# A change to a kernel

A Trainium2 kernel in Tile for eight cores. Each change is traced through the code before it is run; then its result is given, and at the end why.

## The inputs

From the reference program:

~~~python
D_MODEL = 1024
BATCH = 1
SEQ = 256
DEPTH = 1
DEC_BATCH = 1
DEC_SEQ = 512
PAST_LEN = 128
GRID_W = 64
MIX_WIDTH = D_MODEL
NA_HEADS = 8
NA_HEAD_DIM = 64
NA_WIDTH = NA_HEADS * NA_HEAD_DIM
NA_ROWS = 8
NA_COLS = 16
RET_HEADS = 4
RET_HEAD_DIM = 128
RET_WIDTH = RET_HEADS * RET_HEAD_DIM
RET_CHUNK = 128
ROPE_BASE = 10000.0
IN_COLS = 3 * NA_WIDTH + 4 * RET_WIDTH
PEER_HEADS = 8
PEER_QDIM = 256
PEER_HALF = PEER_QDIM // 2
N_KEYS = 128
N_EXPERTS = N_KEYS * N_KEYS
PEER_TOPK = 16
PEER_BLOCK = 128
EPS = 1e-6
kernel_name = 'hymba_na_retnet_peer_encoder'
_drawn_inputs = setup_float32
def setup_float32(seed: int = 0) -> dict:
    key = jax.random.key(0)
    ks = jax.random.split(key, 16)
    f32 = jnp.float32
    base = 1.0 - 2.0 ** (-5.0 - jnp.arange(RET_HEADS, dtype=f32))
    logit = jnp.log(base) - jnp.log1p(-base)
    return {
        'x_prompt': jax.random.normal(ks[0], (BATCH, SEQ, D_MODEL), f32),
        'x_sample': jax.random.normal(ks[1], (DEC_BATCH, DEC_SEQ, D_MODEL), f32),
        'norm1_g': 1.0 + 0.02 * jax.random.normal(ks[2], (DEPTH, D_MODEL), f32),
        'w_in': jax.random.normal(ks[3], (DEPTH, D_MODEL, IN_COLS), f32) * D_MODEL ** -0.5,
        'na_rpb': 0.1 * jax.random.normal(ks[4], (DEPTH, NA_HEADS, 2 * NA_ROWS - 1, 2 * NA_COLS - 1), f32),
        'ret_decay_fwd': logit[None, :] + 0.1 * jax.random.normal(ks[5], (DEPTH, RET_HEADS), f32),
        'ret_decay_bwd': logit[None, :] + 0.1 * jax.random.normal(ks[6], (DEPTH, RET_HEADS), f32),
        'ret_norm_g': 1.0 + 0.02 * jax.random.normal(ks[7], (DEPTH, RET_WIDTH), f32),
        'w_out': jax.random.normal(ks[8], (DEPTH, MIX_WIDTH, D_MODEL), f32) * MIX_WIDTH ** -0.5,
        'norm2_g': 1.0 + 0.02 * jax.random.normal(ks[9], (DEPTH, D_MODEL), f32),
        'peer_w_q': jax.random.normal(ks[10], (DEPTH, D_MODEL, PEER_HEADS * PEER_QDIM), f32) * D_MODEL ** -0.5,
        'peer_sub_keys': jax.random.normal(ks[11], (DEPTH, PEER_HEADS, 2, N_KEYS, PEER_HALF), f32) * PEER_HALF ** -0.5,
        'peer_u': jax.random.normal(ks[12], (DEPTH, N_EXPERTS, D_MODEL), f32) * D_MODEL ** -0.5,
        'peer_v': 0.5 * jax.random.normal(ks[13], (DEPTH, N_EXPERTS, D_MODEL), f32),
        'final_g': 1.0 + 0.02 * jax.random.normal(ks[14], (D_MODEL,), f32),
    }
def setup_float32(seed=0):
    import zlib
    import numpy as np
    out = dict(_drawn_inputs(seed))
    spreads = {}
    factors = {}
    for name, (base, spread) in spreads.items():
        noise = np.random.default_rng([zlib.crc32(name.encode()), seed]).standard_normal(out[name].shape)
        drawn = base * np.exp(spread * noise) if base else spread * noise
        out[name] = __import__('jax').numpy.asarray(drawn.astype(out[name].dtype))
    for name, factor in factors.items():
        out[name] = (out[name] * factor).astype(out[name].dtype)
    return out
def setup_inputs():
    return {k: jnp.asarray(v).astype(jnp.bfloat16) for k, v in setup_float32(0).items()}
~~~

## The kernel

This version passes the check below. Parts that the changes do not touch are left out, as marked.

~~~python
import math
import numpy as np
import concourse.bass as bass
from concourse import mybir
BF = mybir.dt.bfloat16
H = mybir.dt.float16
F32 = mybir.dt.float32
I16 = mybir.dt.int16
I32 = mybir.dt.int32
ACT = mybir.ActivationFunctionType
ALU = mybir.AluOpType
AX = mybir.AxisListType
GROUPS = [list(range(8))]
EPS = 1e-6
NEG = -30000.0
def input_shard_spec():
    chip = ("core_a", "core_b", "hbm")
    return {"peer_u": (None, chip, None), "peer_v": (None, chip, None)}
def _consts():
    inv = 1.0 / (10000.0 ** (np.arange(0, 128, 2, dtype=np.float64) / 128.0))
    pos = np.arange(512, dtype=np.float64)
    ang = np.concatenate([inv, inv])[:, None] * pos[None, :]
    cos = np.cos(ang)
    sin = np.sin(ang)
    sin[64:] *= -1.0
    rotq, diff = [], []
    p = np.arange(128)
    for par in range(2):
        qp = np.concatenate([32 * r + 16 * par + np.arange(16) for r in range(8)])
        qs = np.concatenate([64 * r + 32 * par + np.arange(32) for r in range(8)])
        idx = np.concatenate([qp, qs])
        rotq.append(np.concatenate([cos[:, idx], sin[:, idx]], axis=1))
        ms = np.arange(14) - 6
        ds = (64 * ms[:, None] + np.arange(32)[None, :] + 32 * par).reshape(-1)
        mp = np.arange(12) - 4
        dp = (32 * mp[:, None] + np.arange(16)[None, :] + 16 * par).reshape(-1)
        d = np.concatenate([ds, dp])[None, :] - p[:, None]
        diff.append(np.concatenate([np.maximum(d, 0), np.maximum(-d, 0)], axis=1))
    c = np.arange(64)
    cs = np.clip(c - 8, 0, 48)
    inside = (c[None, :] >= cs[:, None]) & (c[None, :] < cs[:, None] + 16)
    mask = np.where(inside, 0.0, NEG)
    mask = np.concatenate([mask, mask], axis=0)
    main = np.concatenate(
        [np.eye(128), np.tile(np.arange(128.0)[None, :], (128, 1)), mask, cos, sin], axis=1
    )
    return (
        main.astype(np.float16),
        np.stack(rotq).astype(np.float16),
        np.stack(diff).astype(np.int16),
        np.eye(128, dtype=np.float32),
        np.tile(np.arange(128, dtype=np.int32)[None, :], (128, 1)),
        np.tile(np.repeat(np.arange(128), 8).astype(np.float16)[None, :], (128, 1)),
    )
def kernel(tc, ins, outs):
    nc = tc.nc
    c_main, c_rotq, c_diff, c_id32, c_iota, c_iota8 = _consts()
    d_main = nc.inline_tensor(c_main, name="c_main")
    d_rotq = nc.inline_tensor(c_rotq, name="c_rotq")
    d_diff = nc.inline_tensor(c_diff, name="c_diff")
    d_id32 = nc.inline_tensor(c_id32, name="c_id32")
    d_iota8 = nc.inline_tensor(c_iota8, name="c_iota8")
    d_iota = nc.inline_tensor(c_iota, name="c_iota")
    pid = nc.partition_id()
    head = pid // 2
    par = pid % 2
    xp, xs = ins["x_prompt"][0], ins["x_sample"][0]
    w_in = ins["w_in"][0].rearrange("(k p) c -> p k c", p=128)
    with (
        tc.sbuf_pool(name="keep", bufs=1) as keep,
        tc.psum_pool(name="psa", bufs=4) as psa,
        tc.psum_pool(name="psb", bufs=4) as psb,
    ):
        cm = keep.tile([128, 1344], H, name="cm")
        ident = cm[:, 0:128]
        iota = cm[:, 128:256]
        id32 = keep.tile([128, 128], F32, name="id32")
        iota32 = keep.tile([128, 128], I32, name="iota32")
        ut = keep.tile([128, 8, 2048], BF, name="ut", tag="ut")
        wq = keep.tile([128, 8, 2048], BF, name="wq", tag="wq")
        keysT = keep.tile([128, 2048], BF, name="keysT")
        fgb = keep.tile([96, 1024], BF, name="fgb")
        x2 = keep.tile([96, 1024], F32, name="x2")
        h2T = keep.tile([128, 8, 96], H, name="h2T")
        h2all = keep.tile([128, 8, 768], H, name="h2all", tag="h2all")
        mhalf = keep.tile([128, 8], F32, name="mhalf")
        nc.gpsimd.memset(mhalf[:], -0.5)
        def rsqrt(out, in_, n, scale):
            m = in_.shape[1]
            t = keep.tile([128, 8], F32, name="rs_t", tag="rs_t", bufs=4)
            nc.vector.tensor_scalar(t[0:n, 0:m], in_, scale, EPS, ALU.mult, ALU.add)
            nc.gpsimd.tensor_tensor(out, t[0:n, 0:m], mhalf[0:n, 0:m], ALU.pow)
        def warm(rhs, lhsT, n):
            jp = psb.tile([128, 512], F32, name="jp", tag="b")
            for _ in range(n):
                nc.tensor.matmul(jp[0 : lhsT.shape[1], 0 : rhs.shape[1]], lhsT, rhs, start=True, stop=True)
        def after(ld, trig, why):
            tc.add_manual_dep(
                ld.ins,
                trig.ins.name,
                mybir.DependencyInfo(mybir.DependencyClass.Sync, mybir.DependencyReason.DATA),
                reason=why,
            )
        with tc.sbuf_pool(name="early", bufs=1) as ea:
            tab = ea.tile([128, 1], F32, name="tab")
            nc.scalar.activation(tab[:], mhalf[:, 0:1], ACT.Tanh)
            xo = ea.tile([96, 1024], BF, name="xo")
            nc.sync.dma_start(out=xo[0:32, :], in_=xp[bass.ds(pid * 32, 32), :])
            nc.scalar.dma_start(out=xo[32:96, :], in_=xs[bass.ds(pid * 64, 64), :])
            g1b = ea.tile([96, 1024], BF, name="g1b")
            nc.sync.dma_start(out=g1b[:], in_=ins["norm1_g"][0:1, :].partition_broadcast(96))
            rp = ea.tile([15, 128], BF, name="rp")
            nc.vector.memset(rp[:], 0.0)
            nc.gpsimd.dma_start(out=rp[:, 48:79], in_=ins["na_rpb"][0, bass.ds(pid, 1)].rearrange("a r c -> (a r) c"))
            nc.sync.dma_start(out=cm[:], in_=d_main[:, :])
            dec = ea.tile([128, 2], BF, name="dec")
            nc.gpsimd.dma_start(out=dec[:, 0:1], in_=ins["ret_decay_fwd"][0:1, bass.ds(head, 1)].partition_broadcast(128))
            nc.gpsimd.dma_start(out=dec[:, 1:2], in_=ins["ret_decay_bwd"][0:1, bass.ds(head, 1)].partition_broadcast(128))
            ng = ea.tile([128, 1], BF, name="ng")
            nc.gpsimd.dma_start(out=ng[:], in_=ins["ret_norm_g"][0, bass.ds(head * 128, 128)].unsqueeze(1))
            w = ea.tile([128, 8, 704], BF, name="w")
            def load_na(s):
                return nc.sync.dma_start(out=w[:, :, 64 * s : 64 * s + 64], in_=w_in[:, :, bass.ds(512 * s + 64 * pid, 64)])
            def load_ret(j, s):
                return nc.sync.dma_start(
                    out=w[:, :, 192 + 128 * j : 320 + 128 * j],
                    in_=w_in[:, :, bass.ds(1536 + 512 * s + 128 * head, 128)],
                )
            load_na(0)
            load_na(1)
            load_na(2)
            load_ret(0, 2)
            d_rp = nc.dram_tensor("d_rp", [64, 15, 128], BF)
            nc.sync.dma_start(out=d_rp[:, :, :].rearrange("c r w -> r c w"), in_=rp[:].unsqueeze(1).broadcast_to([15, 64, 128]))
            t2 = ea.tile([128, 15, 64], BF, name="t2")
            nc.gpsimd.memset(t2[:, 0:1, :], 0.0)
            rp_ap = d_rp[:, :, :]
            nc.sync.dma_start(out=t2[0:64, :, :], in_=bass.AP(rp_ap.tensor, 63, [[15 * 128 - 1, 64], [128, 15], [1, 64]]))
            nc.sync.dma_start(out=t2[64:128, 1:15, :], in_=bass.AP(rp_ap.tensor, 63, [[15 * 128 - 1, 64], [128, 14], [1, 64]]))
            h1 = ea.tile([96, 1024], H, name="h1", tag="xh")
            h1T = ea.tile([128, 8, 96], H, name="h1T")
            hT = ea.tile([128, 8, 768], H, name="hT")
            ssq = ea.tile([96, 2], F32, name="ssq")
            ssum = ea.tile([96, 1], F32, name="ssum")
            rstd = ea.tile([96, 1], F32, name="rstd")
            junk = ea.tile([96, 1024], BF, name="junk", tag="junk")
            xg = ea.tile([96, 1024], F32, name="xg", tag="pT512")
            nc.scalar.activation(junk[:, 0:512], xo[:, 0:512], ACT.Square, accum_out=ssq[:, 0:1])
            nc.vector.scalar_tensor_tensor(
                junk[:, 512:1024], xo[:, 512:1024], 1.0, xo[:, 512:1024], ALU.mult, ALU.mult, accum_out=ssq[:, 1:2]
            )
            nc.vector.tensor_tensor(ssum[:], ssq[:, 0:1], ssq[:, 1:2], ALU.add)
            rsqrt(rstd[:], ssum[:], 96, 1.0 / 1024)
            for hf in range(2):
                hs = slice(hf * 512, (hf + 1) * 512)
                nc.vector.tensor_tensor(xg[:, hs], xo[:, hs], g1b[:, hs], ALU.mult)
            pt = psb.tile([128, 8, 128], H, name="pt", tag="b")
            for hf in range(2):
                hs = slice(hf * 512, (hf + 1) * 512)
                nc.vector.tensor_scalar(h1[:, hs], xg[:, hs], rstd[:], None, ALU.mult)
                for k in range(4 * hf, 4 * hf + 4):
                    nc.tensor.transpose(pt[:, k, 0:96], h1[:, k * 128 : (k + 1) * 128], ident[0:96, 0:96])
                if hf == 0:
                    nc.scalar.copy(h1T[:, 0:4, :], pt[:, 0:4, 0:96])
                else:
                    h1_done = nc.vector.tensor_copy(h1T[:, 4:8, :], pt[:, 4:8, 0:96])
            warm(cm[:, 0:512], ident, 14)
            with tc.collective(replica_groups=GROUPS, shared_outs=[hT[:]], sems=1) as cc:
                inc = cc.remote_dma_broadcast_einops(
                    hT[:], h1T[:].rearrange("p k t -> p (k t)"), remote_sem=cc.sems[0], repeat="R p f -> S p R f"
                )
                cc.wait_inc(cc.sems[0], inc, acquire=[hT[:]])
                trig0 = cc.last_trigger
            h4 = hT[:].rearrange("p r (k t) -> p r k t", k=8)
            why = "loads behind the gather of the rows"
            after(load_ret(1, 1), trig0, why)
            diff = ea.tile([128, 1280], I16, name="diff")
            after(nc.sync.dma_start(out=diff[:], in_=d_diff[bass.ds(par, 1)].rearrange("a p c -> (a p) c")), trig0, why)
            after(load_ret(2, 0), trig0, why)
            rotq = ea.tile([128, 768], H, name="rotq")
            after(nc.sync.dma_start(out=rotq[:], in_=d_rotq[bass.ds(par, 1)].rearrange("a p c -> (a p) c")), trig0, why)
            after(load_ret(3, 3), trig0, why)
            t2m = ea.tile([128, 15, 64], H, name="t2m")
            nc.gpsimd.tensor_tensor(t2m[:], t2[:], cm[:, 256:320].unsqueeze(1).broadcast_to([128, 15, 64]), ALU.add)
            keys_rows = ins["peer_sub_keys"][0].rearrange("h s n c -> (h s n) c")
            after(nc.sync.dma_start_transpose(out=keysT[:].unsqueeze(1), in_=keys_rows), trig0, why)
            after(nc.sync.dma_start_transpose(out=ut[:, :, 0:512], in_=ins["peer_u"][0, 0:512, :]), trig0, why)
            wo = ea.tile([128, 8, 1024], BF, name="wo")
            wo_src = ins["w_out"][0].rearrange("(k p) d -> p k d", p=128)
            for k in range(2):
                after(nc.sync.dma_start(out=wo[:, 4 * k : 4 * k + 4, :], in_=wo_src[:, 4 * k : 4 * k + 4, :]), trig0, why)
            g2b = ea.tile([96, 1024], BF, name="g2b")
            after(nc.sync.dma_start(out=g2b[:], in_=ins["norm2_g"][0:1, :].partition_broadcast(96)), trig0, why)
            wq_src = ins["peer_w_q"][0].rearrange("(k p) c -> p k c", p=128)
            def load_wq(c, trig):
                after(
                    nc.sync.dma_start(out=wq[:, :, c * 256 : (c + 1) * 256], in_=wq_src[:, :, c * 256 : (c + 1) * 256]),
                    trig,
                    "weights of the queries",
                )
            for c in range(2):
                load_wq(c, trig0)
            nd = ea.tile([128, 2], F32, name="nd")
            ab = ea.tile([128, 2], F32, name="ab")
            lg = ea.tile([128, 2], F32, name="lg")
            after(nc.vector.tensor_scalar(nd[:], dec[:], -1.0, None, ALU.mult), h1_done, "decays behind the norm")
            nc.vector.tensor_tensor(ab[:], nd[:], dec[:], ALU.max)
            nc.scalar.activation(ab[:], ab[:], ACT.Exp, scale=-1.0)
            nc.scalar.activation(ab[:], ab[:], ACT.Ln, bias=1.0)
            nc.scalar.activation(tab[:], ab[:, 0:1], ACT.Tanh)
            nc.vector.tensor_scalar(nd[:], dec[:], 0.0, None, ALU.min)
            nc.vector.tensor_tensor(lg[:], nd[:], ab[:], ALU.subtract)
            lsc = ea.tile([128, 1], F32, name="lsc")
            nc.vector.memset(lsc[:], -0.5 * math.log(128.0))
            ngh = ea.tile([128, 1], F32, name="ngh")
            after(nc.vector.tensor_scalar(ngh[:], ng[:], 0.5, None, ALU.mult), h1_done, "gain behind the norm")
            dl = ea.tile([128, 640], F32, name="dl", tag="dl")
            nc.vector.tensor_scalar(dl[:], diff[:, 0:640], lg[:, 0:1], None, ALU.mult)
            nc.vector.scalar_tensor_tensor(dl[:], diff[:, 640:1280], lg[:, 1:2], dl[:], ALU.mult, ALU.add)
            dmat = ea.tile([128, 640], H, name="dmat")
            nc.scalar.activation(dmat[:], dl[:], ACT.Exp, bias=lsc[:])
            blocks = ((0, 256), (256, 512))
            def rows_of(k, t0):
                return h4[:, :, k, 0:32] if t0 == 0 else h4[:, :, k, 32:96]
            hqp = ea.tile([128, 8, 8, 16], H, name="hqp")
            hqs = ea.tile([128, 8, 8, 32], H, name="hqs")
            hN = ea.tile([128, 8, 768], H, name="hN", tag="hN")
            for kk in range(0, 8, 4):
                nc.vector.tensor_copy(
                    hN[:, kk : kk + 4, 256:768].rearrange("p k (r t) -> p r k t", r=8), h4[:, :, kk : kk + 4, 32:96]
                )
            nc.gpsimd.tensor_copy(hN[:, :, 0:256].rearrange("p k (r t) -> p r k t", r=8), h4[:, :, :, 0:32])
            nc.gpsimd.tensor_copy(hqp[:], h4[:, :, :, bass.ds(par * 16, 16)])
            nc.gpsimd.tensor_copy(hqs[:], h4[:, :, :, bass.ds(par * 32 + 32, 32)])
            send1 = ea.tile([128, 8, 144], H, name="send1")
            recv1 = ea.tile([128, 8, 144], H, name="recv1")
            nc.gpsimd.memset(send1[64:128, :, 0:96], 0.0)
            qT = ea.tile([64, 768], H, name="qT")
            kT = ea.tile([64, 768], H, name="kT")
            rkT = ea.tile([128, 768], H, name="rkT")
            rqT = ea.tile([128, 384], H, name="rqT")
            sg = ea.tile([128, 384], F32, name="sg", tag="dl")
            v = ea.tile([128, 6, 192], H, name="v")
            pTs = [ea.tile([128, tn // 128, tn], H, name="pT", tag=f"pT{tn}") for _, tn in blocks]
            sts = [ea.tile([128, 2, 128], H, name="st0"), ea.tile([128, 4, 256], H, name="st1")]
            mv = ea.tile([128, 3, 2], F32, name="mv")
            rr = ea.tile([128, 3], F32, name="rr")
            def bank():
                return psb.tile([128, 512], F32, name="psj", tag="b")
            def project_qk(t0, tn):
                ps = bank()
                for k in range(8):
                    nc.tensor.matmul(ps[:, 0:tn], w[:, k, 0:128], rows_of(k, t0), start=k == 0, stop=k == 7)
                nc.scalar.mul(qT[:, t0 : t0 + tn], ps[0:64, 0:tn], 0.125)
                nc.vector.tensor_copy(kT[:, t0 : t0 + tn], ps[64:128, 0:tn])
            def rotate(out, ps, n, cos, sin):
                t0_ = ea.tile([128, 512], H, name="t0", tag="t0", bufs=2)
                t1 = ea.tile([128, 512], H, name="t1", tag="t1", bufs=2)
                t3 = ea.tile([128, 512], H, name="t3", tag="t3", bufs=2)
                nc.scalar.copy(t0_[:, 0:n], ps[:, 0:n])
                nc.vector.tensor_tensor(t3[0:64, 0:n], t0_[64:128, 0:n], sin[64:128], ALU.mult)
                nc.vector.tensor_tensor(t3[64:128, 0:n], t0_[0:64, 0:n], sin[0:64], ALU.mult)
                nc.vector.tensor_tensor(t1[:, 0:n], t0_[:, 0:n], cos, ALU.mult)
                nc.vector.tensor_tensor(out, t1[:, 0:n], t3[:, 0:n], ALU.add)
            def project_rk(t0, tn):
                ps = bank()
                for k in range(8):
                    nc.tensor.matmul(ps[:, 0:tn], w[:, k, 320:448], rows_of(k, t0), start=k == 0, stop=k == 7)
                rotate(rkT[:, t0 : t0 + tn], ps, tn, cm[:, 320 : 320 + tn], cm[:, 832 : 832 + tn])
            def project_q(ps, c0):
                for q, o, n in ((hqp, 0, 128), (hqs, 128, 256)):
                    for k in range(8):
                        nc.tensor.matmul(ps[:, o : o + n], w[:, k, c0 : c0 + 128], q[:, :, k, :], start=k == 0, stop=k == 7)
            def project_v(n):
                ps = bank()
                for k in range(8):
                    nc.tensor.matmul(ps[:, 0:192], hN[:, k, n * 128 : (n + 1) * 128], w[:, k, 128:320], start=k == 0, stop=k == 7)
                nc.scalar.copy(v[:, n, :], ps[:, 0:192])
            def na_scores(t0, tn, a):
                rows = tn // 64
                s_ps = psa.tile([128, 512], F32, name="s_ps", tag="a")
                s0 = 7 - 2 * a
                nc.tensor.matmul(s_ps[:, 0:tn], ident, t2m[:, s0 : s0 + rows, :].rearrange("p r c -> p (r c)"), start=True, stop=False)
                nc.tensor.matmul(s_ps[:, 0:tn], qT[:, t0 + a * 128 : t0 + (a + 1) * 128], kT[:, t0 : t0 + tn], start=False, stop=True)
                nm = ea.tile([128, 1], F32, name="nm", tag="nm", bufs=4)
                sm = ea.tile([128, 1], F32, name="sm", tag="sm", bufs=6)
                nc.vector.tensor_reduce(nm[:], s_ps[:, 0:tn], AX.X, ALU.max, negate=True)
                pr = ea.tile([128, 512], H, name="pr", tag="pr", bufs=4)
                nc.scalar.activation(pr[:, 0:tn], s_ps[:, 0:tn], ACT.Exp, bias=nm[:], accum_out=sm[:])
                return pr, sm
            def na_probs(t0, tn, a, pr, sm):
                nt = tn // 128
                nc.vector.reciprocal(sm[:], sm[:])
                nc.vector.tensor_scalar(pr[:, 0:tn], pr[:, 0:tn], sm[:], None, ALU.mult)
                pt = psb.tile([128, 8, 128], H, name="pt", tag="b")
                for kt in range(nt):
                    nc.tensor.transpose(pt[:, kt, :], pr[:, kt * 128 : (kt + 1) * 128], ident)
                nc.scalar.copy(pTs[t0 // 256][:, 0:nt, a * 128 : (a + 1) * 128], pt[:, 0:nt, :])
            def na_out(t0, tn):
                nt = tn // 128
                o_ps = psa.tile([128, 512], F32, name="o_ps", tag="a")
                for kt in range(nt):
                    nc.tensor.matmul(
                        o_ps[0:64, 0:tn], v[:, t0 // 128 + kt, 0:64], pTs[t0 // 256][:, kt, 0:tn], start=kt == 0, stop=kt == nt - 1
                    )
                c0 = 0 if t0 == 0 else 32
                nc.scalar.copy(send1[0:64, :, c0 : c0 + tn // 8], o_ps[0:64, 0:tn].rearrange("p (r i) -> p r i", r=8))
            def ret_scores(t0, kt):
                q0, qn = (0, 128) if t0 == 0 else (128, 256)
                s_ps = psa.tile([128, 512], F32, name="s_ps", tag="a")
                nc.tensor.matmul(s_ps[:, 0:qn], rkT[:, t0 + kt * 128 : t0 + (kt + 1) * 128], rqT[:, q0 : q0 + qn], start=True, stop=True)
                off = 448 + 16 * (4 - 4 * kt) if t0 == 0 else 32 * (6 - 2 * kt)
                nc.vector.tensor_tensor(sts[t0 // 256][:, kt, 0:qn], s_ps[:, 0:qn], dmat[:, off : off + qn], ALU.mult)
            def ret_out(t0, rpt):
                nk, nj, j0 = (2, 1, 0) if t0 == 0 else (4, 2, 1)
                st = sts[t0 // 256]
                o_ps = psa.tile([128, 512], F32, name="o_ps", tag="a")
                for j in range(nj):
                    for kt in range(nk):
                        nc.tensor.matmul(
                            o_ps[:, j * 128 : (j + 1) * 128],
                            st[:, kt, j * 128 : (j + 1) * 128],
                            v[:, t0 // 128 + kt, 64:192],
                            start=kt == 0,
                            stop=kt == nk - 1,
                        )
                    bs = ea.tile([128, 6], F32, name="bs", tag="bs", bufs=2)
# ... lines 328 to 330 left out
                for j in range(nj):
                    on = ea.tile([128, 128], H, name="on", tag="on", bufs=2)
# ... lines 333 to 335 left out
                    nc.tensor.transpose(rpt[:, j0 + j, :], on[:], ident)
            def ret_send(o, n, f0, f1, rpt):
                nc.vector.scalar_tensor_tensor(
                    send1[:, :, f0:f1],
                    rpt[:].rearrange("p j c -> p (j c)")[:, o : o + n].rearrange("p (r i) -> p r i", r=8),
                    ngh[:],
                    sg[:, o : o + n].rearrange("p (r i) -> p r i", r=8),
                    ALU.mult,
                    ALU.mult,
                )
# ... lines 346 to 366 left out
            rpt = psb.tile([128, 8, 128], H, name="pt", tag="b")
# ... lines 368 to 382 left out
            with tc.collective(replica_groups=GROUPS, shared_outs=[recv1[:]], sems=1) as cc:
                inc = cc.remote_dma_broadcast_einops(recv1[:], send1[:], remote_sem=cc.sems[0], rearrange="R p S f -> S p R f")
                cc.wait_inc(cc.sems[0], inc, acquire=[recv1[:]])
                trig1 = cc.last_trigger
            for c in range(2, 8):
                load_wq(c, trig1)
            after(nc.sync.dma_start(out=iota32[:], in_=d_iota[:, :]), trig1, "loads behind the exchange")
            mix = ea.tile([128, 8, 96], H, name="mix")
# ... lines 391 to 395 left out
            x2g = ea.tile([96, 1024], F32, name="x2g", tag="hN")
            ssq2 = ea.tile([96, 2], F32, name="ssq2")
            ssum2 = ea.tile([96, 1], F32, name="ssum2")
            rstd2 = ea.tile([96, 1], F32, name="rstd2")
            for hf in range(2):
                hs = slice(hf * 512, (hf + 1) * 512)
                ps = psa.tile([128, 512], F32, name="ps", tag="a")
# ... lines 403 to 405 left out
                junk2 = ea.tile([96, 512], BF, name="junk2", tag="junk")
# ... lines 407 to 411 left out
            h2 = ea.tile([96, 1024], H, name="h2", tag="xh")
            pt = psb.tile([128, 8, 128], H, name="pt", tag="b")
# ... lines 414 to 422 left out
        with tc.collective(replica_groups=GROUPS, shared_outs=[h2all[:]], sems=1) as cc:
            inc = cc.remote_dma_broadcast_einops(
                h2all[:], h2T[:].rearrange("p k t -> p (k t)"), remote_sem=cc.sems[0], repeat="R p f -> S p R f"
            )
            gathered = cc.wait_inc(cc.sems[0], inc, acquire=[h2all[:]])
            trigger = cc.last_trigger
        with tc.sbuf_pool(name="late", bufs=1, reuse_waits="tile") as la:
            vt = la.tile([128, 16, 1024], BF, name="vt")
# ... lines 431 to 438 left out
            iota8 = la.tile([128, 128, 8], H, name="iota8", tag="iota8")
# ... lines 440 to 444 left out
            qh = la.tile([128, 16, 96], H, name="qh", tag="qh")
            sc = la.tile([96, 16, 128], F32, name="sc", tag="sc")
            for q4 in range(4):
                ps = psb.tile([128, 4, 128], F32, name="psq", tag="b")
# ... lines 449 to 455 left out
            for q4 in range(4):
                ps = psb.tile([128, 4, 128], F32, name="psq", tag="b")
# ... lines 458 to 468 left out
            act = la.tile([128, 2, 16, 384], BF, name="act")
            todo = [(b, i) for i in range(16) for b in range(2)]
            def first_product(n):
                for _ in range(min(n, len(todo))):
                    b, i = todo.pop(0)
                    ps = psa.tile([128, 512], F32, name="ps", tag="a")
# ... lines 475 to 487 left out
            top = la.tile([96, 16, 16], F32, name="top")
# ... lines 489 to 492 left out
            ti = la.tile([96, 8, 2, 16], I32, name="ti")
# ... lines 494 to 498 left out
            cand = la.tile([96, 8, 54], F32, name="cand")
            cidx = la.tile([96, 8, 54], I32, name="cidx")
# ... lines 501 to 517 left out
            mx = la.tile([96, 8], F32, name="mx")
# ... lines 519 to 523 left out
            best = la.tile([96, 8, 16], F32, name="best")
# ... lines 525 to 528 left out
            ent = la.tile([96, 3, 128], F32, name="ent", tag="ent")
            bi = la.tile([96, 2, 128], I32, name="bi")
# ... lines 531 to 535 left out
            den = la.tile([96, 8, 16], F32, name="den")
# ... lines 537 to 540 left out
            z = la.tile([96, 8], F32, name="z")
# ... lines 542 to 545 left out
            pe = psb.tile([128, 3, 128], F32, name="pe", tag="b")
            for j in range(3):
                nc.tensor.transpose(pe[:, j, 0:96], ent[:, j, :], id32[0:96, 0:96])
            entT = la.tile([128, 3, 96], H, name="entT")
            nc.vector.tensor_copy(entT[:], pe[:, :, 0:96])
            gs = keep.tile([128, 2, 8, 768], H, name="gs", tag="wq")
            gall = la.tile([128, 2, 8, 768], H, name="gall", tag="gall")
            for b in range(2):
                for t8 in range(6):
                    oh = la.tile([128, 2, 128, 8], H, name="oh", tag="oh", bufs=3)
# ... lines 556 to 561 left out
                    for half in range(2):
                        pg = psb.tile([128, 4, 128], F32, name="pg", tag="b")
# ... lines 564 to 566 left out
                        dst = gs[:, b].rearrange("p s (i t) -> p s i t", i=16)[:, :, :, t0 : t0 + 4].rearrange("p s i t -> p t (s i)")
                        nc.scalar.copy(dst, pg[:])
                        first_product(1)
                with tc.collective(replica_groups=GROUPS, shared_outs=[gall[:, b]], sems=1) as cc:
                    inc = cc.remote_dma_broadcast_einops(gall[:, b], gs[:, b], remote_sem=cc.sems[0], rearrange="R p S f -> S p R f")
                    cc.wait_inc(cc.sems[0], inc, acquire=[gall[:, b]])
            first_product(32)
            for b in range(2):
                for i in range(16):
                    a4 = act[:, b, i, :].rearrange("p (m r u) -> p m r u", m=3, r=8)
                    g4 = gall[:, b].rearrange("p r (i m u) -> p i m r u", i=16, m=3)[:, i]
                    nc.vector.tensor_tensor(a4, a4, g4, ALU.mult)
            osum = la.tile([96, 1024], BF, name="osum", tag="ent")
            x3g = la.tile([96, 1024], F32, name="x3g", tag="sc")
            sq3 = la.tile([96, 1024], BF, name="sq3", tag="qh")
            ssq3 = la.tile([96, 2], F32, name="ssq3")
            rstd3 = la.tile([96, 1], F32, name="rstd3")
            fin = la.tile([96, 1024], BF, name="fin", tag="iota8")
            fall = la.tile([96, 8, 1024], BF, name="fall", tag="gall")
            last = keep.tile([16, 3, 1024], F32, name="last", tag="h2all")
            osl = la.tile([16, 1024], BF, name="osl", tag="cidx")
            fall2 = keep.tile([16, 8, 1024], BF, name="fall2", tag="ut")
            sql = last[:, 2, 0:512].bitcast(BF)
            finl = last[:, 2, 512:1024].bitcast(BF)
            o_s = outs[1][0].rearrange("(r p) d -> p r d", r=8)
            def final_norm(p0, p1, x2_, os_, x3g_, sq_, fin_, alone):
                p = slice(p0, p1)
                for hf in range(2):
                    hs = slice(hf * 512, (hf + 1) * 512)
                    nc.vector.tensor_tensor(x2_[p, hs], x2_[p, hs], os_[p, hs], ALU.add)
                    if alone:
                        nc.scalar.activation(sq_[p, hs], x2_[p, hs], ACT.Square, accum_out=ssq3[p, hf : hf + 1])
                    else:
                        nc.vector.scalar_tensor_tensor(
                            sq_[p, hs], x2_[p, hs], 1.0, x2_[p, hs], ALU.mult, ALU.mult, accum_out=ssq3[p, hf : hf + 1]
                        )
                t = la.tile([96, 1], F32, name="s3", tag="s3", bufs=2)
                nc.vector.tensor_tensor(x3g_[p, 0:512], x2_[p, 0:512], fgb[p, 0:512], ALU.mult)
                nc.vector.tensor_tensor(t[p, :], ssq3[p, 0:1], ssq3[p, 1:2], ALU.add)
                nc.vector.tensor_scalar(t[p, :], t[p, :], 1.0 / 1024, EPS, ALU.mult, ALU.add)
                nc.gpsimd.tensor_tensor(rstd3[p, :], t[p, :], mhalf[p, 0:1], ALU.pow)
                nc.vector.tensor_tensor(x3g_[p, 512:1024], x2_[p, 512:1024], fgb[p, 512:1024], ALU.mult)
                if alone:
                    nc.vector.tensor_scalar(fin_[p, 0:640], x3g_[p, 0:640], rstd3[p, :], None, ALU.mult)
                    nc.scalar.mul(fin_[p, 640:1024], x3g_[p, 640:1024], rstd3[p, :])
                else:
                    nc.vector.tensor_scalar(fin_[p, :], x3g_[p, :], rstd3[p, :], None, ALU.mult)
            def gather(dst, src):
                with tc.collective(replica_groups=GROUPS, shared_outs=[dst], sems=1) as cc:
                    inc = cc.remote_dma_broadcast_einops(dst, src, remote_sem=cc.sems[0], repeat="R p f -> S p R f")
                    cc.wait_inc(cc.sems[0], inc, acquire=[dst])
            for b in range(2):
                for m in range(3):
                    y = la.tile([128, 1024], BF, name="y", tag="oh", bufs=3)
                    for hf in range(2):
                        ps = psa.tile([128, 512], F32, name="ps", tag="a")
                        for i in range(16):
                            nc.tensor.matmul(
                                ps[:], act[:, b, i, m * 128 : (m + 1) * 128], vt[:, i, hf * 512 : (hf + 1) * 512], start=i == 0, stop=i == 15
                            )
                        if hf == 0 or 3 * b + m in (4,):
                            nc.scalar.copy(y[:, hf * 512 : (hf + 1) * 512], ps[:])
                        else:
                            nc.vector.tensor_copy(y[:, 512:1024], ps[:])
                    t = 3 * b + m
                    o16 = osum[16 * t : 16 * t + 16, :] if t < 5 else osl[:]
                    with tc.collective(replica_groups=GROUPS, shared_outs=[o16], shared_ins=[y[:]], sems=1) as cc:
                        inc = cc.remote_dma_broadcast_einops(o16, y[:], remote_sem=cc.sems[0], reduce="R (S p) n -> S p n", op=ALU.add)
                        cc.wait_inc(cc.sems[0], inc, acquire=[o16], acquire_for_writing=[y[:]])
                        trig5 = cc.last_trigger
                    if t == 1:
                        nc.sync.dma_start(out=last[:, 0, :], in_=x2[80:96, :])
                    if t == 3:
                        final_norm(0, 64, x2, osum, x3g, sq3, fin, False)
                        gather(fall[0:64], fin[0:64, :])
                    if t == 4:
                        final_norm(64, 80, x2, osum, x3g, sq3, fin, False)
            gather(fall[64:80], fin[64:80, :])
            why = "stores behind the last reduction"
            after(nc.scalar.dma_start(out=outs[0][0].rearrange("(r p) d -> p r d", r=8), in_=fall[0:32]), trig5, why)
            after(nc.sync.dma_start(out=o_s[0:48], in_=fall[32:80]), trig5, why)
            final_norm(0, 16, last[:, 0, :], osl, last[:, 1, :], sql, finl, True)
            gather(fall2[:], finl)
            nc.sync.dma_start(out=o_s[48:64], in_=fall2[:])
~~~

## The check

Each version is built for the chip and then run in the instruction-level simulator with its race detector on. The run must end, and the outputs must be finite and agree with the reference within bounds. A version can fail by a data race, a semaphore race, a deadlock, NaN or inf, wrong values, a read of memory that it has not written, or a refusal by the build. The simulator fills memory that was never written with NaN and refuses most reads of bytes that still belong to an earlier tile. Tile gives a tile its slot at its first write; tiles of one tag take their slots in the order in which the code first writes them, while other ready work may be reordered; a deadlock over slots is found when the kernel is built. The race detector takes semaphore waits and drains, with what follows from them, as order. Queue order serves between TensorE's matmuls and transposes, except in the row-tile case below; on another engine it does not order a compute instruction's write after an earlier compute instruction's read, whatever the distance. It also counts as data races, when nothing orders them, two engines on one PSUM bank and 32-partition quadrant, reads included; two matmuls from different row tiles of one tiling mode into one bank and quadrant; and two Pool instructions in which different Q7 cores both read or both write the same 16 partitions, the cores being counted from each operand's start partition. A wait on an engine's compute instruction covers its earlier compute instructions. Most reads of SBUF or PSUM bytes last written under another tensor's name are refused, padding included.

## Change 1, to the kernel above

~~~diff
--- before.py
+++ after.py
@@ -104,20 +104,22 @@
         with tc.sbuf_pool(name="early", bufs=1) as ea:
             tab = ea.tile([128, 1], F32, name="tab")
             nc.scalar.activation(tab[:], mhalf[:, 0:1], ACT.Tanh)
+            rp = ea.tile([16, 128], BF, name="rp")
+            nc.vector.memset(rp[:], 0.0)
+            nc.sync.dma_start(out=rp[1:16, 48:79], in_=ins["na_rpb"][0, bass.ds(pid, 1)].rearrange("a r c -> (a r) c"))
             xo = ea.tile([96, 1024], BF, name="xo")
+            nc.scalar.dma_start(out=xo[32:96, :], in_=xs[bass.ds(pid * 64, 64), :])
             nc.sync.dma_start(out=xo[0:32, :], in_=xp[bass.ds(pid * 32, 32), :])
-            nc.scalar.dma_start(out=xo[32:96, :], in_=xs[bass.ds(pid * 64, 64), :])
             g1b = ea.tile([96, 1024], BF, name="g1b")
             nc.sync.dma_start(out=g1b[:], in_=ins["norm1_g"][0:1, :].partition_broadcast(96))
-            rp = ea.tile([15, 128], BF, name="rp")
-            nc.vector.memset(rp[:], 0.0)
-            nc.gpsimd.dma_start(out=rp[:, 48:79], in_=ins["na_rpb"][0, bass.ds(pid, 1)].rearrange("a r c -> (a r) c"))
-            nc.sync.dma_start(out=cm[:], in_=d_main[:, :])
+            nc.sync.dma_start(out=cm[:, 0:320], in_=d_main[:, 0:320])
             dec = ea.tile([128, 2], BF, name="dec")
             nc.gpsimd.dma_start(out=dec[:, 0:1], in_=ins["ret_decay_fwd"][0:1, bass.ds(head, 1)].partition_broadcast(128))
             nc.gpsimd.dma_start(out=dec[:, 1:2], in_=ins["ret_decay_bwd"][0:1, bass.ds(head, 1)].partition_broadcast(128))
             ng = ea.tile([128, 1], BF, name="ng")
             nc.gpsimd.dma_start(out=ng[:], in_=ins["ret_norm_g"][0, bass.ds(head * 128, 128)].unsqueeze(1))
+            d_rp = nc.dram_tensor("d_rp", [1, 16, 128], BF)
+            nc.sync.dma_start(out=d_rp[0], in_=rp[:])
             w = ea.tile([128, 8, 704], BF, name="w")
             def load_na(s):
                 return nc.sync.dma_start(out=w[:, :, 64 * s : 64 * s + 64], in_=w_in[:, :, bass.ds(512 * s + 64 * pid, 64)])
@@ -128,15 +130,14 @@
                 )
             load_na(0)
             load_na(1)
+            t2 = ea.tile([128, 15, 64], BF, name="t2")
+            rp_ap = d_rp[:, :, :]
+            for half in range(2):
+                nc.sync.dma_start(
+                    out=t2[64 * half : 64 * half + 64, :, :],
+                    in_=bass.AP(rp_ap.tensor, 128 - 128 * half + 63, [[2048, 1], [-1, 64], [128, 15], [1, 64]]),
+                )
             load_na(2)
-            load_ret(0, 2)
-            d_rp = nc.dram_tensor("d_rp", [64, 15, 128], BF)
-            nc.sync.dma_start(out=d_rp[:, :, :].rearrange("c r w -> r c w"), in_=rp[:].unsqueeze(1).broadcast_to([15, 64, 128]))
-            t2 = ea.tile([128, 15, 64], BF, name="t2")
-            nc.gpsimd.memset(t2[:, 0:1, :], 0.0)
-            rp_ap = d_rp[:, :, :]
-            nc.sync.dma_start(out=t2[0:64, :, :], in_=bass.AP(rp_ap.tensor, 63, [[15 * 128 - 1, 64], [128, 15], [1, 64]]))
-            nc.sync.dma_start(out=t2[64:128, 1:15, :], in_=bass.AP(rp_ap.tensor, 63, [[15 * 128 - 1, 64], [128, 14], [1, 64]]))
             h1 = ea.tile([96, 1024], H, name="h1", tag="xh")
             h1T = ea.tile([128, 8, 96], H, name="h1T")
             hT = ea.tile([128, 8, 768], H, name="hT")
@@ -164,7 +165,7 @@
                     nc.scalar.copy(h1T[:, 0:4, :], pt[:, 0:4, 0:96])
                 else:
                     h1_done = nc.vector.tensor_copy(h1T[:, 4:8, :], pt[:, 4:8, 0:96])
-            warm(cm[:, 0:512], ident, 14)
+            warm(cm[:, 0:320], ident, 16)
             with tc.collective(replica_groups=GROUPS, shared_outs=[hT[:]], sems=1) as cc:
                 inc = cc.remote_dma_broadcast_einops(
                     hT[:], h1T[:].rearrange("p k t -> p (k t)"), remote_sem=cc.sems[0], repeat="R p f -> S p R f"
@@ -174,6 +175,8 @@
             h4 = hT[:].rearrange("p r (k t) -> p r k t", k=8)
             why = "loads behind the gather of the rows"
             after(load_ret(1, 1), trig0, why)
+            after(nc.sync.dma_start(out=cm[:, 320:1344], in_=d_main[:, 320:1344]), trig0, why)
+            after(load_ret(0, 2), trig0, why)
             diff = ea.tile([128, 1280], I16, name="diff")
             after(nc.sync.dma_start(out=diff[:], in_=d_diff[bass.ds(par, 1)].rearrange("a p c -> (a p) c")), trig0, why)
             after(load_ret(2, 0), trig0, why)
@@ -615,36 +618,41 @@
                 with tc.collective(replica_groups=GROUPS, shared_outs=[dst], sems=1) as cc:
                     inc = cc.remote_dma_broadcast_einops(dst, src, remote_sem=cc.sems[0], repeat="R p f -> S p R f")
                     cc.wait_inc(cc.sems[0], inc, acquire=[dst])
+            def reduce_to(dst, src):
+                with tc.collective(replica_groups=GROUPS, shared_outs=[dst], shared_ins=[src], sems=1) as cc:
+                    inc = cc.remote_dma_broadcast_einops(dst, src, remote_sem=cc.sems[0], reduce="R (S p) n -> S p n", op=ALU.add)
+                    cc.wait_inc(cc.sems[0], inc, acquire=[dst], acquire_for_writing=[src])
+                    return cc.last_trigger
             for b in range(2):
                 for m in range(3):
+                    t = 3 * b + m
                     y = la.tile([128, 1024], BF, name="y", tag="oh", bufs=3)
                     for hf in range(2):
+                        hs = slice(hf * 512, (hf + 1) * 512)
                         ps = psa.tile([128, 512], F32, name="ps", tag="a")
                         for i in range(16):
-                            nc.tensor.matmul(
-                                ps[:], act[:, b, i, m * 128 : (m + 1) * 128], vt[:, i, hf * 512 : (hf + 1) * 512], start=i == 0, stop=i == 15
-                            )
-                        if hf == 0 or 3 * b + m in (4,):
-                            nc.scalar.copy(y[:, hf * 512 : (hf + 1) * 512], ps[:])
+                            nc.tensor.matmul(ps[:], act[:, b, i, m * 128 : (m + 1) * 128], vt[:, i, hs], start=i == 0, stop=i == 15)
+                        if t == 5 and hf == 1:
+                            nc.scalar.copy(y[:, 512:768], ps[:, 0:256])
+                            nc.vector.tensor_copy(y[:, 768:1024], ps[:, 256:512])
                         else:
-                            nc.vector.tensor_copy(y[:, 512:1024], ps[:])
-                    t = 3 * b + m
-                    o16 = osum[16 * t : 16 * t + 16, :] if t < 5 else osl[:]
-                    with tc.collective(replica_groups=GROUPS, shared_outs=[o16], shared_ins=[y[:]], sems=1) as cc:
-                        inc = cc.remote_dma_broadcast_einops(o16, y[:], remote_sem=cc.sems[0], reduce="R (S p) n -> S p n", op=ALU.add)
-                        cc.wait_inc(cc.sems[0], inc, acquire=[o16], acquire_for_writing=[y[:]])
-                        trig5 = cc.last_trigger
+                            nc.scalar.copy(y[:, hs], ps[:])
+                        if t == 5:
+                            trig5 = reduce_to(osl[:, hs], y[:, hs])
+                    if t < 5:
+                        reduce_to(osum[16 * t : 16 * t + 16, :], y[:])
                     if t == 1:
                         nc.sync.dma_start(out=last[:, 0, :], in_=x2[80:96, :])
                     if t == 3:
                         final_norm(0, 64, x2, osum, x3g, sq3, fin, False)
                         gather(fall[0:64], fin[0:64, :])
                     if t == 4:
-                        final_norm(64, 80, x2, osum, x3g, sq3, fin, False)
-            gather(fall[64:80], fin[64:80, :])
+                        final_norm(64, 80, x2, osum, x3g, sq3, fin, True)
             why = "stores behind the last reduction"
             after(nc.scalar.dma_start(out=outs[0][0].rearrange("(r p) d -> p r d", r=8), in_=fall[0:32]), trig5, why)
-            after(nc.sync.dma_start(out=o_s[0:48], in_=fall[32:80]), trig5, why)
+            after(nc.sync.dma_start(out=o_s[0:32], in_=fall[32:64]), trig5, why)
+            gather(fall[64:80], fin[64:80, :])
+            nc.sync.dma_start(out=o_s[32:48], in_=fall[64:80])
             final_norm(0, 16, last[:, 0, :], osl, last[:, 1, :], sql, finl, True)
             gather(fall2[:], finl)
             nc.sync.dma_start(out=o_s[48:64], in_=fall2[:])
~~~

### Trace

1. Hunks in order.
 - Early loads: `rp` grows from 15 to 16 rows and is filled from row 1 by `nc.sync`. The two `xo` loads swap order. Only `cm[:, 0:320]` is loaded early. `d_rp` becomes [1, 16, 128].
 - `t2`: the memset goes, and both 64-partition halves are read from `d_rp` with a -1 step. `load_ret(0, 2)` leaves this place.
 - `warm`: 320 columns, 16 matmuls into `jp` (psb, tag "b").
 - After `trig0`: loads of `cm[:, 320:1344]` and of `w[:, :, 192:320]`.
 - Tail: new `reduce_to`. Tile t=5 is reduced in two column halves of `y` and `osl`, and the copies out of `ps` change engines.
 - `final_norm(64, 80)` takes `alone=True`. The store of `fall` is split, and the gather of rows 64:80 moves below the two stores.

2. Who writes `rp`? `nc.vector.memset(rp[:], 0.0)` covers all 16 rows and 128 columns. The load then puts 15 rows of 31 values at `rp[1:16, 48:79]` (79 - 48 = 31 = 2*16-1). Both sides are BF, so the DMA from SP does no cast, which the Trainium skill (DMA: Bandwidth & Descriptors) reserves for GpSimd. Tile orders the overlapping write after the memset. `d_rp[0]` and `rp[:]` are both [16, 128], so all 2048 elements of DRAM are written.

3. Do the new reads give the same `t2`? The old element for partition c was 63 + c*(1920-1) + 128r + j, which is copy c, row r, column 63 - c + j.
 - Half 0, new: 191 - c + 128r + j, which is row r+1, column 63 - c + j. Row r+1 of the new `rp` is bias row r, so it is equal.
 - Half 1, new: 63 - c + 128r + j, which is row r. For r=0 it is the zero row, as the memset gave. For r=1 it is bias row 0, which the old code put in `t2[64:128, 1]`. At r=14 it is bias row 13, as before.
 - Bounds: half 0 runs from 191-63=128 to 191+1792+63=2046, and half 1 from 0 to 1918. Both stay under 2048. Columns stay within 0..126, so no read crosses a row.

4. Is anything in `t2` unwritten without the memset? Half 0 writes `t2[0:64, :, :]` and half 1 writes `t2[64:128, :, :]`, all 15 rows each. The destination takes partitions from dim 0. The source is DRAM, where a step of -1 is only an address. The innermost run is 64 contiguous elements.

5. Are shapes accepted? The source pattern is [1, 64, 15, 64] and the destination is [64, 15, 64]. Element counts agree at 61,440, and the leading size-1 dim moves nothing. The Trainium skill does not say whether the builder compares ranks. The printed lines show no such refusal, so this stays a small residual risk.

6. Does the read of `d_rp` follow its write? Both name the same DRAM tensor through `rp_ap.tensor`, and the write covers 0..2047. Any footprint computed for the reads, even one that treats -1 crudely, starts at 191 or 63 and lies inside that write. The dependency is therefore found, and a completion wait goes in front of the reads.

7. Which readers of `cm` come before the late part? The transposes use `ident[0:96, 0:96]` (columns 0:128). `warm(cm[:, 0:320], ident, 16)` stays in 0:320. `t2m` uses `cm[:, 256:320]`. The layout is 128+128+64 = 320, then cos 320:832 and sin 832:1344. The first printed use of cos and sin is `project_rk`, defined and called below the late load. Its `cm[:, 832 : 832 + tn]` ends at 1344 at most. A late `ident` would close a cycle with `trig0`, because `h1T` needs it, but `ident` is in the early part. No cycle forms.

8. `warm` output: `jp[0:128, 0:320]` is 1280 bytes, within one bank. Each matmul has `start=True`, nothing reads `jp`, and all are one row tile of TensorE, so queue order serves.

9. `load_ret(0, 2)` writes `w[:, :, 192:320]`. Its reader is `project_v` with `w[:, k, 128:320]`, traced later. Columns 128:192 come from `load_na(2)`, which stays. `w` is thus fully written: 192 from na plus 4*128 = 704.

10. Tail loop, t=0: both halves are copied by `nc.scalar.copy(y[:, hs], ps[:])`, then `reduce_to(osum[0:16, :], y[:])`. t=3 writes `osum[48:64]` and is followed by `final_norm(0, 64)`. t=4 writes `osum[64:80]`. These are the same slices as before.

11. t=5, hf=0: ScalarE writes `y[:, 0:512]`, then the reduction goes into `osl[:, 0:512]`. hf=1: ScalarE copies `ps[:, 0:256]` and VectorE copies `ps[:, 256:512]`, the same bank and quadrants. Can they collide? The PSUM page of the Trainium skill makes even two reads an error there. Tile orders any two engines on one bank of one tensor, so the second copy waits for the first. The 256 columns to 512:768 and the 256 to 768:1024 fill the half.

12. Does the hf=1 write of `y` race with the peers' read of the hf=0 half? The first collective shares `y[:, 0:512]`, and the copies write 512:1024, so the bytes are disjoint. The two accumulating reductions target `osl[:, 0:512]` and `osl[:, 512:1024]`, also disjoint, so no read-modify-write overlaps. Each has its own `cc.sems[0]` and its own increment, so neither wait can be met by the other.

13. Slots: `y` at t=5 takes the slot of t=2 (tag "oh", three buffers). ScalarE's first write waits for t=2's `acquire_for_writing`. VectorE's write comes after ScalarE's read of `ps` through the bank order, hence also behind it. `osl` replaces `cidx` at the first reduction, and the second reduction's readiness is traced behind the first on the same tile. `osum` is filled by five collectives in that same manner.

14. `return cc.last_trigger` inside the `with` evaluates first and then runs the exit. `trig5` ends as the hf=1 trigger, assigned before its use.

15. `final_norm(64, 80, ..., True)`: ScalarE squares `x2[64:80, hs]` with an F32 `accum_out` in `ssq3[64:80]`. Then `fin` gets 0:640 from VectorE and 640:1024 from `nc.scalar.mul` with `rstd3[64:80]` as scale. All operands start at partition 64 in SBUF, and 640 + 384 = 1024. ScalarE stalls here for reduction 4, which depends on nothing of t=5, so this costs time only.

16. Stores: `outs[0]` gets `fall[0:32]`, `o_s[0:32]` gets 32:64, `o_s[32:48]` gets 64:80 after its gather, and `o_s[48:64]` gets `fall2`. For p under 48, row p of `o_s` is partition 32+p of `fall`, and `fall2` gives the last 16, so 64 rows are covered once. The first two stores read rows 0:64, gathered at t=3, disjoint from the later gather. That gather already stood behind the t=5 reduction, so the collectives keep one common order on all cores.

17. Weighing: no certain fault was found. The riskiest new access is the hand-built read of `d_rp` with the leading [2048, 1] and the -1 step. Its indices are closed by the whole write `out=d_rp[0], in_=rp[:]`. Its rank of four against three remains a builder question. Next in risk are the two in-flight reductions on one `y` tile, closed by disjoint columns. The forecast is a pass, with a refusal by the build as the likeliest alternative.

Verdict before the run: it passes the check (chance of passing: 77 in 100).

### Result

The version was refused by the build.

~~~text
ValueError: I-146: neuron-cc cannot compile the DMA traced at kernel.py:163. Its source access pattern on d_rp is [[-1, 64], [128, 15], [1, 64]] ([step, count] in elements, after Bass reshaped it to match the other side), starting at element 191. Dim 0 has a step of -1, and only a later dim may step backwards through DRAM. Issue one DMA for each step of dim 0, or copy in forward order and reorder afterwards (a matmul with a flipped identity reverses the partitions of finite values).
~~~

## Trying a fix

The build refuses the load of `t2` from `d_rp`: a DRAM source may step backwards only in a later dim. Change 1 wrote `[[2048, 1], [-1, 64], [128, 15], [1, 64]]`. The reshape to the destination's three dims drops the size-1 dim, so `[-1, 64]` becomes dim 0. Element 191 is 128 - 0 + 63, so the message names half 0; half 1 would start at 63 with the same step. This repair keeps 64 partitions that each start one column earlier, read with a forward step. With 64 copies of the 16 rows in DRAM, partition c starts c*2048 - c later, a step of 2047. One DMA per partition would need 128 loads. The 16-row `rp`, its zero row and the two-half loop stay.

~~~diff
--- before.py
+++ after.py
@@ -119,6 +119,6 @@
             ng = ea.tile([128, 1], BF, name="ng")
             nc.gpsimd.dma_start(out=ng[:], in_=ins["ret_norm_g"][0, bass.ds(head * 128, 128)].unsqueeze(1))
-            d_rp = nc.dram_tensor("d_rp", [1, 16, 128], BF)
-            nc.sync.dma_start(out=d_rp[0], in_=rp[:])
+            d_rp = nc.dram_tensor("d_rp", [64, 16, 128], BF)
+            nc.sync.dma_start(out=d_rp[:, :, :].rearrange("c r w -> r c w"), in_=rp[:].unsqueeze(1).broadcast_to([16, 64, 128]))
             w = ea.tile([128, 8, 704], BF, name="w")
             def load_na(s):
@@ -136,5 +136,5 @@
                 nc.sync.dma_start(
                     out=t2[64 * half : 64 * half + 64, :, :],
-                    in_=bass.AP(rp_ap.tensor, 128 - 128 * half + 63, [[2048, 1], [-1, 64], [128, 15], [1, 64]]),
+                    in_=bass.AP(rp_ap.tensor, 128 - 128 * half + 63, [[16 * 128 - 1, 64], [128, 15], [1, 64]]),
                 )
             load_na(2)
~~~

Both sources now step 2047, 128 and 1, all forward. Half 0 ends at 191 + 63*2047 + 14*128 + 63 = 131007, inside 64*2048 = 131072 written elements, and half 1 ends 128 earlier. The columns 63 - c + j stay in 0..126, so the values match. The write has the form the passing kernel used, with 16 rows for 15. The main risk is a second fault hidden by the refusal, most likely in the two half reductions at t=5. Chance of passing: 84 in 100.

The patched version passed the check.

The run confirms that both forward reads build and that `t2` gets the right values; the half reductions at t=5, feared in the forecast, pass with it, though the patched version was not run on a chip. The patch cures the fault by removing the backward step. It gives up the single copy in DRAM: `d_rp` again holds 64 copies, now of 16 rows. The zero row and the two-half loop stay. The printed code shows no other backward step.

## Why change 1 failed

The deciding rule comes from the build's message: a DMA's DRAM source may step backwards in a later dim, but not in dim 0 once the pattern has been matched to the other side. A leading dim of size 1 does not hold that place. Before the change, the copies in DRAM let the same diagonal be read with the positive step `15 * 128 - 1`, so the rule was never touched.

On a chip. The build refuses this version, so no program exists and nothing reaches a chip.

The trace in hindsight. Step 4 went wrong: "The source is DRAM, where a step of -1 is only an address." Nothing was checked for that. Step 5 came close. It saw that the leading size-1 dim "moves nothing", but asked only about rank, not which dim becomes the first once that one is dropped. Step 17 named this very access as the riskiest, yet closed it with the coverage of `d_rp`, which answers a different question.

The index sums of step 3 are right: 128 to 2046 and 0 to 1918. Step 6 is loose: the reads' lowest elements are 128 and 0, not 191 and 63, and a footprint that took the step of half 0 as +1 would reach 191 + 63 + 1792 + 63 = 2109, past the written 0..2047. It would still overlap the write, and overlap is what the dependency needs.

Step 12 calls the two reductions "accumulating" and looks for a read-modify-write in `osl`. With `reduce=`, each receiver pulls its slice from all eight cores' `y`, and the semaphore counts the peers' reads of this core's source. The disjoint halves still hold.

To carry over. When the pattern of a DMA's DRAM source has a negative step, drop its size-1 dims, match it to the other side, and check that the backward step is not dim 0.
